# A change to a kernel

A Trainium2 kernel in raw Bass. Each change is traced through the code before it is run; then its result is given, and at the end why.

## The inputs

From the reference program:

~~~python
D_MODEL = 1024
BATCH = 1
SEQ = 256
DEPTH = 2
ATT_HEAD_DIM = D_MODEL // 16
FOX_HEADS = 4
MLSTM_HEADS = 4
MLSTM_HEAD_DIM = D_MODEL // 8
MOBA_HEADS = 4
FOX_W = FOX_HEADS * ATT_HEAD_DIM
MLSTM_W = MLSTM_HEADS * MLSTM_HEAD_DIM
MOBA_W = MOBA_HEADS * ATT_HEAD_DIM
MIX_W = FOX_W + MLSTM_W + MOBA_W
IN_SPLITS = [FOX_W, FOX_W, FOX_W, FOX_HEADS,
             MLSTM_W, MLSTM_W, MLSTM_W, MLSTM_HEADS, MLSTM_HEADS, MLSTM_W,
             MOBA_W, MOBA_W, MOBA_W]
IN_W = sum(IN_SPLITS)
ROPE_DIM = ATT_HEAD_DIM // 4
ROPE_THETA = 500000.0
Q_BLOCK = 128
MLSTM_CHUNK = 128
CONV_WIDTH = 4
MOBA_BLOCK = 256
MOBA_TOPK = 3
N_GROUPS = 4
EXPERTS_PER_GROUP = 8
N_EXPERTS = N_GROUPS * EXPERTS_PER_GROUP
EXPERT_TOPK = 2
D_EXPERT = 512
MOE_BLOCK = 128
ALPHA = (2 * DEPTH) ** 0.25
BETA = (8 * DEPTH) ** -0.25
EPS = 1e-5
kernel_name = 'hymba_fox_mlstm_moba_hmoe_deepnorm'
_drawn_inputs = setup_inputs
def setup_inputs(seed: int = 0) -> dict:
    key = jax.random.key(seed)
    ks = jax.random.split(key, 24)
    nrm = lambda k, shape, scale: jax.random.normal(k, shape, jnp.float32) * scale
    L, D = DEPTH, D_MODEL
    return {
        'x': nrm(ks[0], (BATCH, SEQ, D), 1.0),
        'positions': jnp.broadcast_to(jnp.arange(SEQ, dtype=jnp.int32)[None, :], (BATCH, SEQ)),
        'w_in': nrm(ks[1], (L, D, IN_W), D ** -0.5),
        'b_fox_f': 1.0 + nrm(ks[2], (L, FOX_HEADS), 0.1),
        'b_mlstm_i': nrm(ks[3], (L, MLSTM_HEADS), 0.1),
        'b_mlstm_f': 3.0 + nrm(ks[4], (L, MLSTM_HEADS), 0.5),
        'conv_w': nrm(ks[5], (L, CONV_WIDTH, 2 * MLSTM_W), CONV_WIDTH ** -0.5),
        'g_fox': 1.0 + nrm(ks[6], (L, FOX_W), 0.1),
        'g_mlstm': 1.0 + nrm(ks[7], (L, MLSTM_W), 0.1),
        'g_moba': 1.0 + nrm(ks[8], (L, MOBA_W), 0.1),
        'w_out': nrm(ks[9], (L, MIX_W, D), MIX_W ** -0.5 * BETA),
        'ln1_g': 1.0 + nrm(ks[10], (L, D), 0.1),
        'ln1_b': nrm(ks[11], (L, D), 0.02),
        'w_grp': nrm(ks[12], (L, D, N_GROUPS), D ** -0.5),
        'b_grp': nrm(ks[13], (L, N_GROUPS), 0.01),
        'w_exp_router': nrm(ks[14], (L, D, N_GROUPS, EXPERTS_PER_GROUP), D ** -0.5),
        'b_exp_router': nrm(ks[15], (L, N_GROUPS, EXPERTS_PER_GROUP), 0.01),
        'w_gate': nrm(ks[16], (L, N_EXPERTS, D, D_EXPERT), D ** -0.5),
        'w_up': nrm(ks[17], (L, N_EXPERTS, D, D_EXPERT), D ** -0.5),
        'w_down': nrm(ks[18], (L, N_EXPERTS, D_EXPERT, D), D_EXPERT ** -0.5 * BETA),
        'ln2_g': 1.0 + nrm(ks[19], (L, D), 0.1),
        'ln2_b': nrm(ks[20], (L, D), 0.02),
    }
def setup_inputs(seed=0):
    import zlib
    import numpy as np
    out = dict(_drawn_inputs(seed))
    spreads = {}
    factors = {'b_fox_f': 3.953, 'b_mlstm_i': 64.0, 'b_grp': 39.542, 'b_exp_router': 15.067}
    for name, (base, spread) in spreads.items():
        noise = np.random.default_rng([zlib.crc32(name.encode()), seed]).standard_normal(out[name].shape)
        drawn = base * np.exp(spread * noise) if base else spread * noise
        out[name] = jnp.asarray(drawn.astype(out[name].dtype))
    for name, factor in factors.items():
        out[name] = (out[name] * factor).astype(out[name].dtype)
    return out
~~~

## The kernel

This version passes the check below. Parts that the changes do not touch are left out, as marked.

~~~python
from contextlib import ExitStack
import math
import concourse.bass as bass
from concourse import mybir
ALU = mybir.AluOpType
ACT = mybir.ActivationFunctionType
F32 = mybir.dt.float32
BF16 = mybir.dt.bfloat16
I32 = mybir.dt.int32
AXX = mybir.AxisListType.X
P = 128
SEQ, D, DEPTH = 256, 1024, 2
TT = SEQ // P
KT = D // P
FH, FD = 4, 64
MH, MD = 4, 128
CONV = 4
ROPE_HALF = 8
NG, EG, NE, DE = 4, 8, 32, 512
FT = DE // P
SLOTS = 64
EXTRA = 8
FIRST, BODY, UNITS = 5, 10, 5
ENTRIES = NE + 2 * BODY
WIDE = 2 * SEQ + SLOTS
SEGMENTS = 2 * SEQ // P
ALPHA = (2 * DEPTH) ** 0.25
EPS = 1e-5
BIG = 1e30
CH = 512
NCHUNK = 10
HEADS = 2 * FH + MH
SLOT_OF = [6, 7, 0, 1, 2, 3, 4, 5, 6, 7]
GROUPS, DONE, PAIRS, FINAL = ENTRIES, ENTRIES + 1, ENTRIES + 2, ENTRIES + 3
COLS = [[(0, 512)], [(512, 772), (2308, 2316)], [(2828, 3340)], [(3340, 3596)], [(772, 1284)],
        [(1284, 1796)], [(1796, 2308)], [(2316, 2828)]]
DVE_READ = [1, 2, 3, 4, 5, 6, 7, 7]
ACT_READ = [1, 2, 3, 4, 4, 4, 5, 6]
PAR_DMAS = 15
LANDING = [0, 2, 1, 3, 4, 6, 5, 7]
SOFT_K, MLSTM_K = [0, 6, 1, 7], [2, 4, 3, 5]
GCOL, LN1, LN2, PRM = 32, 40, 56, 72
class Steps:
    def __init__(self, eng, sem, base):
        self.eng, self.sem, self.base, self.n = eng, sem, base, 0
    def __call__(self, ins):
        self.n += 1
        ins.then_inc(self.sem, 1)
        self.eng.wait_ge(self.sem, self.base + self.n)
def kind(j):
    return "fox" if j < FH else "moba" if j < 2 * FH else "mlstm"
def width(j):
    return MD if kind(j) == "mlstm" else FD
def column(j):
    if kind(j) == "fox":
        return j * FD
    if kind(j) == "mlstm":
        return FH * FD + (j - 2 * FH) * MD
    return FH * FD + MH * MD + (j - FH) * FD
def load_at(i):
    r, what = divmod(i, 3)
    return ((r + 1, "gate"), (r, "down"), (r + 1, "up"))[what]
def soft_up_to(j):
    return min(j + 1, 2 * FH)
def mlstm_up_to(j):
    return max(j + 1 - 2 * FH, 0)
def mixer_order():
    between = {(2, 1): ["cum"], (2, 2): ["cat"], (3, 2): [0], (4, 0): [1, "ropeq"], (4, 1): ["ropek", 2],
               (4, 2): [3], (4, 3): [4], (5, 0): [5], (5, 1): [6], (5, 2): [7], (6, 2): [8], (6, 3): [9],
               (7, 0): [10], (7, 1): [11], (7, 2): [12], (7, 3): [13]}
    taps = {4: (3,), 5: (2,), 6: (1,), 7: (0,)}
    for c in range(8):
        for part in range(4):
            yield "proj", c, part
            for e in between.get((c, part), ()):
                yield ("att", e, 0) if isinstance(e, int) else (e, 0, 0)
                for tap in taps.get(e, ()):
                    yield "conv", 0, tap
        if c == 5:
            for tap in range(CONV - 1, -1, -1):
                yield "conv", 1, tap
WARM_START, WARM_NORM, WARM_COPY, WARM_CHOOSE = 20, 24, 8, 8
SOFT, MLS = soft_up_to(HEADS - 1), mlstm_up_to(HEADS - 1)
DVE_LAYER_STEPS = 107
DVE_PAIR_STEPS = 2
ACT_LAYER_STEPS = 1
POOL_LAYER_STEPS = 2
def build(nc, A, out):
    ctx = ExitStack()
    with ctx:
        def sb(name, shape, dt=F32):
            return ctx.enter_context(nc.sbuf_tensor(name, shape, dt))
        def sem(name):
            return ctx.enter_context(nc.semaphore(name))
        ring = sb("ring", [P, 2 * UNITS, KT * CH])
        x = sb("xres", [P, TT, D])
        arena = sb("arena", [P, KT * WIDE])
# ... lines 98 to 115 left out
        alpha_i = sb("alpha_i", [P, P])
# ... lines 117 to 123 left out
        ge = sb("ge", [P, 2, KT])
# ... lines 125 to 133 left out
        cw = sb("cw", [P, PRM])
        bias12 = lent[:, 7936:7948]
        rb36 = sb("rb36", [P, 36])
        wr = bufh[:, 0:KT * (NG + NE)].rearrange("p (k e) -> p k e", k=KT)
# ... lines 138 to 150 left out
        mv = sb("mv", [P, TT, 2])
        rstd = sb("rstd", [P, TT])
        nmr = sb("nmr", [P, TT])
# ... lines 154 to 192 left out
        xT = arena[:, 0:2048].rearrange("p (k t) -> p k t", k=KT)
# ... lines 194 to 214 left out
        PT = bufe[:, 0:768].rearrange("p (b n) -> p b n", b=2)
# ... lines 216 to 219 left out
        ps = [ctx.enter_context(nc.psum_tensor(f"ps{i}", [P, 512], F32)) for i in range(8)]
# ... lines 221 to 224 left out
        par_in, wr_in, ln_in, ln_unit = sem("par_in"), sem("wr_in"), sem("ln_in"), sem("ln_unit")
# ... lines 226 to 229 left out
        dve_step, act_step, pool_step = sem("dve_step"), sem("act_step"), sem("pool_step")
# ... lines 231 to 234 left out
        tr_dve, tr_act = sem("tr_dve"), sem("tr_act")
# ... lines 236 to 254 left out
        logits = sem("logits")
        gdiff, gexp, vdiff, vexp = sem("gdiff"), sem("gexp"), sem("vdiff"), sem("vexp")
# ... lines 257 to 264 left out
        windows_ready, hot_ready, tail_zero = sem("windows_ready"), sem("hot_ready"), sem("tail_zero")
        over_read = sem("over_read")
        gathered, xs_dve, xs_act, xg_ready = sem("gathered"), sem("xs_dve"), sem("xs_act"), sem("xg_ready")
        gate_used, up_used, down_used = sem("gate_used"), sem("up_used"), sem("down_used")
        low_used, last_half = sem("low_used"), sem("last_half")
        combined, silued, h_ready, h_tr, hT_ready = sem("combined"), sem("silued"), sem("h_ready"), sem("h_tr"), sem("hT_ready")
        wt_ready, y_dve, y_act = sem("wt_ready"), sem("y_dve"), sem("y_act")
        acc_done = sem("acc_done")
        out_sem = sem("out_sem")
        dve_held, act_held, pe_held, pool_held = sem("dve_held"), sem("act_held"), sem("pe_held"), sem("pool_held")
        gate_rows = nc.dram_tensor("gate_rows", (8, SEQ), F32).ap()
        block = ctx.enter_context(nc.Block())
        def bc(ap, shape):
            return ap.to_broadcast(shape)
        def slot(s, n=CH):
            return ring[:, s, 0:KT * n].rearrange("p (k n) -> p k n", k=KT)
        @block.sync
        def _(sp):
            with nc.allow_non_contiguous_dma(reason="256 positions"):
                sp.dma_start(pos_i[:, :], A["positions"][0].rearrange("(t p) -> p t", p=P)).then_inc(pos_in, 16)
            sp.dma_start(x[:, :, :], A["x"][0].rearrange("(t p) d -> p t d", p=P)).then_inc(x_in, 16)
            def load_chunk(l, c):
                s = slot(SLOT_OF[c])
                if c >= 8:
                    src = A["w_out"][l].rearrange("(k p) n -> p k n", k=KT)[:, :, (c - 8) * CH:(c - 7) * CH]
                    sp.dma_start(s[:, :, :], src).then_inc(chunk_in[c], 16)
                    return
                at = 0
                for a, b in COLS[c]:
                    src = A["w_in"][l].rearrange("(k p) n -> p k n", k=KT)[:, :, a:b]
                    sp.dma_start(s[:, :, at:at + b - a], src).then_inc(chunk_in[c], 16)
                    at += b - a
            def load_pair(l, u, part, e):
                w = {"gate": "w_gate", "up": "w_up", "down": "w_down"}[part]
                for q in range(2):
                    rows = slice(e[q], e[q] + 1) if isinstance(e[q], int) else bass.ds(e[q], 1)
                    src = A[w][l].rearrange("e (p k) n -> e p (k n)", p=P)[rows]
                    sp.dma_start(ring[:, 2 * u + q, :],
                                 src.rearrange("a p n -> (a p) n")).then_inc(expert_in[u], 16)
            def load_halves(l, u, part, e, low, high):
                for half, landed in ((0, low), (1, high)):
                    for q in range(2):
                        if part == "down":
                            src = A["w_down"][l].rearrange("e (p f) n -> e p f n", p=P)[bass.ds(e[q], 1)]
                            sp.dma_start(ring[:, 2 * u + q, :].rearrange("p (f n) -> p f n", f=FT)[:, :, half * CH:(half + 1) * CH],
                                         src.rearrange("a p f n -> (a p) f n")[:, :, half * CH:(half + 1) * CH]).then_inc(landed, 16)
                        else:
                            cols = slice(half * KT // 2 * CH, (half + 1) * KT // 2 * CH)
                            src = A["w_" + part][l].rearrange("e (p k) n -> e p (k n)", p=P)[bass.ds(e[q], 1)]
                            sp.dma_start(ring[:, 2 * u + q, cols], src.rearrange("a p n -> (a p) n")[:, cols]).then_inc(landed, 16)
# ... lines 315 to 318 left out
            for l in range(DEPTH):
# ... lines 320 to 352 left out
                def load_pieces(i, pieces, part_free, used, part_in):
                    r, part = load_at(i)
                    u = (i + 2) % UNITS
                    for j, (k0, k1) in enumerate(pieces):
# ... lines 357 to 361 left out
                        for q in range(2):
                            src = A["w_" + part][l].rearrange("e (p k) n -> e p (k n)", p=P)[2 * r + q]
                            sp.dma_start(ring[:, 2 * u + q, k0 * CH:k1 * CH], src[:, k0 * CH:k1 * CH]).then_inc(
                                expert_in[u] if last else part_in, 16)
                load_pieces(3, ((0, 1), (1, 2), (2, 4), (4, 8)), gate_part, gate_used, early_in)
# ... lines 367 to 389 left out
        def _(pool):
# ... lines 391 to 418 left out
            g.tensor_scalar(base_e[:, :], iota_e[:, :], float(SLOTS), None, ALU.mult)
            g.tensor_scalar(alpha_i[:, :], ident[:, :], ALPHA, None, ALU.mult).then_inc(consts_ready, 1)
            pool.wait_ge(trig, 2)
            for l in range(DEPTH):
# ... lines 423 to 430 left out
                def row(n):
                    g.tensor_tensor(masked[n % 2][:, 0:P], rowsb[:, n, 0:P], masks[:, 0:P], ALU.add)
                    g.tensor_tensor(masked[n % 2][:, P:3 * P], rowsb[:, n, :], masks[:, P:3 * P], ALU.add).then_inc(row_made, 1)
                pool.wait_ge(read_dve, 7 * l + DVE_READ[2])
                pool.wait_ge(read_act, 6 * l + ACT_READ[2])
                for tt in range(TT):
# ... lines 437 to 446 left out
                    pool.wait_ge(roped, 2 * l + tt + 1)
                def powers(n, of, to):
                    pool.wait_ge(var_ready, 6 * l + n + 1)
                    g.tensor_tensor(to, of, bc(mhalf[:, 0:1], of.shape) if len(of.shape) == 2 else
                                    bc(mhalf[:, :].unsqueeze(2), of.shape), ALU.pow).then_inc(rstd_ready, 1)
                def pick(r, dynamic, only=range(2)):
                    for q in only:
                        i = bass.ds(2 * dynamic + q, 1) if dynamic is not None else slice(2 * r + q, 2 * r + q + 1)
                        at = pool.value_load(tabw[0:1, i], min_val=0, max_val=2 * SEQ)
                        last = g.tensor_copy(xg[r % 2][q], xs[:, :, bass.ds(at, SLOTS)])
                    last.then_inc(xg_ready, 1)
                def segment_in(s):
                    pool.wait_ge(xs_dve, SEGMENTS * KT // 2 * l + KT // 2 * (s + 1))
                    pool.wait_ge(xs_act, SEGMENTS * KT // 2 * l + KT // 2 * (s + 1))
                def pick_rows():
# ... lines 462 to 465 left out
                    for k in range(0, KT, 2):
                        pool.wait_ge(xs_dve if k < KT // 2 else xs_act, SEGMENTS * KT // 2 * l + k % (KT // 2) + 2)
                        g.tensor_copy(xg[0][1][:, k:k + 2, :], xs[:, k:k + 2, bass.ds(at, SLOTS)]).then_inc(first_ready, 1)
                    pool.sem_inc(xg_ready, 1)
                    segment_in(1)
# ... lines 471 to 497 left out
                for q in range(2):
                    for tt in range(TT):
                        powers(2 + 2 * q + tt, mv[:, tt, 1:2], rstd[:, tt:tt + 1])
                    if q == 0:
                        pool.wait_ge(proj, NCHUNK * (l + 1))
                        g.iota(iota_fi, pattern=[[1, 2 * SEQ]], base=1, channel_multiplier=0).then_inc(iota_int, 1)
                        pool.wait_ge(iota_int, l + 1)
                        g.tensor_copy(iota_f, iota_fi).then_inc(iota_ready, 1)
                        pool.wait_ge(gathered, KT * l + 1)
                        pool.sem_inc(pool_held, 1)
                        g.memset(xs[:, :, 2 * SEQ:WIDE], 0.0).then_inc(tail_zero, 1)
                        pick_rows()
                assert st.n == POOL_LAYER_STEPS, st.n
        @block.scalar
        def _(act):
            a = nc.scalar
            def evac_tr(l, q):
                at = (LN2, LN1)[q]
                for b in (1, 3):
                    act.wait_ge(tr_bank, 12 * l + 8 * q + b + 1)
                    for k in (2 * b, 2 * b + 1):
                        a.activation(xT[:, k, :], ps[4 + b][:, (k % 2) * SEQ:(k % 2 + 1) * SEQ], ACT.Identity,
                                     bias=cw[:, at + KT + k:at + KT + k + 1], scale=cw[:, at + k:at + k + 1]).then_inc(tr_act, 1)
            act.wait_ge(ln_unit, 2)
            act.wait_ge(angles, 1)
            a.activation(sin[:, :, :], ang_s[:, :, :], ACT.Sin).then_inc(trig, 1)
            a.activation(cos[:, :, :], ang_c[:, :, :], ACT.Sin).then_inc(trig, 1)
            for l in range(DEPTH):
                st = Steps(act, act_step, l * ACT_LAYER_STEPS)
                evac_tr(l, 0)
                with nc.allow_non_contiguous_dma(reason="small parameters"):
                    act.dma_start(prm[0:GCOL, :], A["conv_w"][bass.ds(l, 1)].rearrange("a j (c p) -> (a j c) p", p=P)).then_inc(par_in, 16)
                    for i, n in enumerate(("b_fox_f", "b_mlstm_i", "b_mlstm_f")):
                        act.dma_start(bias12[:, 4 * i:4 * i + 4], A[n][bass.ds(l, 1)].to_broadcast([P, 4])).then_inc(par_in, 16)
                    for n, lo, hi in (("g_fox", GCOL, GCOL + 2), ("g_mlstm", GCOL + 2, GCOL + 6), ("g_moba", GCOL + 6, LN1),
                                      ("ln1_g", LN1, LN1 + 8), ("ln1_b", LN1 + 8, LN2), ("ln2_g", LN2, LN2 + 8), ("ln2_b", LN2 + 8, PRM)):
                        act.dma_start(prm[lo:hi, :], A[n][bass.ds(l, 1)].rearrange("a (k p) -> (a k) p", p=P)).then_inc(par_in, 16)
                    for i, n in enumerate(("ln1_g", "ln1_b")):
                        act.dma_start(ge[:, i, :], A[n][bass.ds(l, 1)].rearrange("a (p k) -> (a p) k", k=KT)).then_inc(par_in, 16)
                    act.dma_start(rb36[:, 0:NG], A["b_grp"][bass.ds(l, 1)].to_broadcast([P, NG])).then_inc(par_in, 16)
                    act.dma_start(rb36[:, NG:36], A["b_exp_router"][bass.ds(l, 1)].rearrange("a g e -> a (g e)").to_broadcast([P, NE])).then_inc(par_in, 16)
                act.sem_inc(par_issued, 1)
                def router_weights():
                    with nc.allow_non_contiguous_dma(reason="router weights by rows"):
                        act.dma_start(wr[:, :, 0:NG], A["w_grp"][bass.ds(l, 1)].rearrange("a (k p) g -> (a p) k g", k=KT)).then_inc(wr_in, 16)
                        act.dma_start(wr[:, :, NG:NG + NE], A["w_exp_router"][bass.ds(l, 1)].rearrange("a (k p) g e -> (a p) k (g e)", k=KT)).then_inc(wr_in, 16)
                def chunk(c):
                    act.wait_ge(proj, NCHUNK * l + c + 1)
                def finished(c):
                    if c in (4, 5):
                        return
                    chunk(c)
                    if c == 0:
                        a.activation(kf[:, :, :].rearrange("p c t -> p (c t)"), ps[1][:, :], ACT.Copy).then_inc(read_act, 1)
                    elif c == 1:
                        a.activation(v[:, 1, 0:256], ps[3][:, 0:256], ACT.Copy)
                        a.activation(z12[:, 1, :], ps[3][:, 256:268], ACT.Copy).then_inc(read_act, 1)
                        act.wait_ge(az_ready, l + 1)
                        st(a.activation(ls[:, :, :], az[:, :, :], ACT.Exp))
                        a.activation(az[:, :, :], ls[:, :, :], ACT.Ln, bias=1.0).then_inc(ln_ready, 1)
                    elif c == 2:
                        a.activation(bqk[:, 1, :], ps[1][:, :], ACT.Copy).then_inc(read_act, 1)
                    elif c == 3:
                        a.activation(v[:, 1, 768:1024], ps[3][:, 0:256], ACT.Copy).then_inc(read_act, 1)
                        router_weights()
                    elif c == 6:
                        a.activation(v[:, 1, 256:768], ps[1][:, :], ACT.Copy).then_inc(read_act, 1)
                    elif c == 7:
                        a.activation(sg[:, 0, :], ps[2][:, :], ACT.Sigmoid)
                        a.activation(sg[:, 1, :], ps[3][:, :], ACT.Sigmoid).then_inc(read_act, 1)
                def attend(it):
                    if it < HEADS:
                        j, b = it, it % 2
                        act.wait_ge(maxed, HEADS * l + j + 1)
                        if kind(j) == "mlstm":
# ... lines 573 to 575 left out
                            a.activation(em[:, j % 4, :], em[:, j % 4, :], ACT.Exp)
                            a.activation(Wm[:, P:3 * P], masked[b][:, P:3 * P], ACT.Exp, bias=nmx[:, j % 4, 1:2]).then_inc(wexp_done, 1)
                        else:
                            if j >= 2:
# ... lines 580 to 611 left out
                def copy_out(b, n):
                    act.wait_ge(tr_bank, 4 + 12 * l + n)
                    for k in (2 * b, 2 * b + 1):
                        a.activation(yT[:, k, :], ps[4 + b][:, k % 2 * SEQ:(k % 2 + 1) * SEQ], ACT.Copy,
                                     scale=cw[:, GCOL + k:GCOL + k + 1]).then_inc(tr_act, 1)
                for tt in range(TT):
                    act.wait_ge(y_gated, 2 * l + tt + 1)
                    for j in range(2 * FH, HEADS):
                        last = a.activation(junk_m[:, tt, (j - 2 * FH) * MD:(j - 2 * FH + 1) * MD], y[:, tt, column(j):column(j) + MD], ACT.Square,
                                            accum_out=ms[:, tt, j:j + 1])
                last.then_inc(squared, 1)
                copy_out(3, 2)
                copy_out(1, 3)
                def normalise(q):
                    for tt in range(TT if q == 0 or l < DEPTH - 1 else 1):
                        act.wait_ge(stats_ready, 4 * l + 2 * q + tt + 1)
                        for half in range(TT - tt):
                            last = a.activation(x[:, tt, half * CH:(half + 1) * CH], ps[2 * half + tt][:, :], ACT.Identity,
                                                bias=nmr[:, tt:tt + 1], scale=rstd[:, tt:tt + 1])
                        last.then_inc(normed, 1)
                normalise(0)
                evac_tr(l, 1)
                act.wait_ge(gdiff, l + 1)
                a.activation(e4[:, :, :], d4[:, :, :], ACT.Exp).then_inc(gexp, 1)
                act.wait_ge(vdiff, l + 1)
                a.activation(ex[:, :, :], dd[:, :, :], ACT.Exp).then_inc(vexp, 1)
                def rows_in(s):
                    act.wait_ge(gathered, 2 * SEGMENTS * l + 2 * s + 2)
                    for k in range(KT // 2, KT):
                        a.activation(xs[:, k, s * P:(s + 1) * P], ps[7][:, k % 4 * P:(k % 4 + 1) * P], ACT.Identity,
                                     bias=ge[:, 1, k:k + 1], scale=ge[:, 0, k:k + 1]).then_inc(xs_act, 1)
                rows_in(0)
                act.wait_ge(table_ready, l + 1)
# ... lines 645 to 653 left out
                def pair(n):
                    act.wait_ge(gate_used, n + 2)
                    act.wait_ge(h_ready, n + 1)
                    a.activation(sil, ps[4][:, :], ACT.Silu).then_inc(silued, 1)
                    act.wait_ge(down_used, n + 1)
                    a.activation(ym[:, CH:2 * CH], ps[7][:, :], ACT.Copy).then_inc(y_act, 1)
                for i in range(2):
                    pair(act.snap(done + i))
# ... lines 662 to 665 left out
                act.wait_ge(down_used, end)
                a.activation(ym[:, CH:2 * CH], ps[7][:, :], ACT.Copy).then_inc(y_act, 1)
                normalise(1)
                assert st.n == ACT_LAYER_STEPS, st.n
        @block.vector
        def _(dve):
            d = nc.vector
            st = Steps(dve, dve_setup, 0)
            for i in range(2):
                d.memset(cw[:, LN2 + KT * i:LN2 + KT * (i + 1)], 1.0 - i).then_inc(ln_unit, 1)
            dve.wait_ge(ln_unit, 2)
            dve.wait_ge(pos_in, 16)
# ... lines 678 to 685 left out
            st(d.tensor_scalar(kk[:, :, :], ang[:, :, :], 1 / (2 * math.pi), None, ALU.mult))
            st(d.tensor_scalar(kk[:, :, :], kk[:, :, :], magic, None, ALU.add))
            st(d.tensor_scalar(kk[:, :, :], kk[:, :, :], magic, None, ALU.subtract))
            for c in (c1, c2, c3):
                st(d.scalar_tensor_tensor(ang[:, :, :], kk[:, :, :], -c, ang[:, :, :], ALU.mult, ALU.add))
            pi = 3.1415925
            d.tensor_scalar(ang_s[:, :, :], ang[:, :, :], pi, -pi, ALU.min, ALU.max)
            st(d.tensor_scalar(ang_c[:, :, :], ang[:, :, :], math.pi / 2, None, ALU.add))
            st(d.tensor_scalar(kk[:, :, :], ang_c[:, :, :], math.pi, -2 * math.pi, ALU.is_gt, ALU.mult))
            st(d.tensor_tensor(ang_c[:, :, :], ang_c[:, :, :], kk[:, :, :], ALU.add))
            d.tensor_scalar(ang_c[:, :, :], ang_c[:, :, :], pi, -pi, ALU.min, ALU.max).then_inc(angles, 1)
            def evac_tr(l, q):
                at = (LN2, LN1)[q]
                for b in (0, 2):
                    dve.wait_ge(tr_bank, 12 * l + 8 * q + b + 1)
                    for k in (2 * b, 2 * b + 1):
                        d.tensor_scalar(xT[:, k, :], ps[4 + b][:, (k % 2) * SEQ:(k % 2 + 1) * SEQ],
                                        cw[:, at + k:at + k + 1], cw[:, at + KT + k:at + KT + k + 1],
                                        ALU.mult, ALU.add).then_inc(tr_dve, 1)
            for l in range(DEPTH):
                st = Steps(dve, dve_step, l * DVE_LAYER_STEPS)
                evac_tr(l, 0)
                dve.wait_ge(consts_ready, 1)
                def chunk(c):
                    dve.wait_ge(proj, NCHUNK * l + c + 1)
                def conv(q, j):
                    back = CONV - 1 - j
                    if back == 0:
                        chunk(4 + q)
                    for c in range(MH):
                        u = ps[2 * q + c // 2][:, (c % 2) * SEQ:(c % 2 + 1) * SEQ]
                        w = cw[:, j * 8 + 4 * q + c:j * 8 + 4 * q + c + 1]
                        o = qkm[:, 4 * q + c, :]
                        if back == 0:
# ... lines 720 to 727 left out
                def finished(c):
                    if c in (0, 1, 2, 3, 6):
                        chunk(c)
                    if c == 0:
                        u = ps[0][:, :].rearrange("p (c t) -> p c t", c=2)
                        d.tensor_scalar(qf[:, :, :], u, FD ** -0.5, None, ALU.mult).then_inc(read_dve, 1)
                    elif c == 1:
                        d.tensor_copy(v[:, 0, 0:256], ps[2][:, 0:256])
                        d.tensor_copy(z12[:, 0, :], ps[2][:, 256:268]).then_inc(read_dve, 1)
                        gates()
                    elif c == 2:
                        d.tensor_copy(bqk[:, 0, :], ps[0][:, :]).then_inc(read_dve, 1)
                    elif c == 3:
                        d.tensor_copy(v[:, 0, 768:1024], ps[2][:, 0:256]).then_inc(read_dve, 1)
                    elif c == 6:
                        d.tensor_copy(v[:, 0, 256:768], ps[0][:, :]).then_inc(read_dve, 1)
                def gates():
# ... lines 745 to 753 left out
                    dve.wait_ge(cw_tr, l + 1)
                    d.tensor_copy(cw[:, :], ps[7][:, 384:384 + PRM]).then_inc(cw_ready, 1)
                    dve.wait_ge(cw_ready, l + 1)
                    dve.wait_ge(ln_ready, l + 1)
# ... lines 758 to 806 left out
                def mean_squares(h0, h1, w):
                    last = d.tensor_scalar(ms[:, :, h0:h1], ms[:, :, h0:h1], 1.0 / w, EPS, ALU.mult, ALU.add)
                    last.then_inc(var_ready, 1)
                def scale_heads(tt, a0, a1, w, h0):
                    u = y[:, tt, a0:a1].rearrange("p (h w) -> p h w", w=w)
                    return d.tensor_tensor(u, u, bc(ms[:, tt, h0:h0 + 4].unsqueeze(2), [P, 4, w]), ALU.mult)
# ... lines 813 to 853 left out
                for b in (2,):
                    dve.wait_ge(tr_bank, 4 + 12 * l + 4)
                    d.tensor_scalar(yT[:, 2 * b, :], ps[4 + b][:, 0:SEQ], cw[:, GCOL + 2 * b:GCOL + 2 * b + 1], None,
                                    ALU.mult).then_inc(tr_dve, 1)
                    d.tensor_scalar(yT[:, 2 * b + 1, :], ps[4 + b][:, SEQ:2 * SEQ], cw[:, GCOL + 2 * b + 1:GCOL + 2 * b + 2],
                                    None, ALU.mult).then_inc(tr_dve, 1)
                def layer_norm(q, ready):
                    for half, tt in ((0, 0), (0, 1), (1, 0), (1, 1)):
                        ready(tt, half)
                        last = d.bn_stats(bns[:, tt, half, :], ps[2 * half + tt][:, :])
                        if half == 1:
                            st(last)
                            dve.sem_inc(dve_held, 1)
                            st(d.bn_aggr(mv[:, tt, :], bns[:, tt, :, :].rearrange("p a b -> p (a b)")))
                            d.tensor_scalar(mv[:, tt, 1:2], mv[:, tt, 1:2], EPS, None, ALU.add).then_inc(var_ready, 1)
                            dve.wait_ge(rstd_ready, 6 * l + 2 * q + tt + 3)
                            d.scalar_tensor_tensor(nmr[:, tt:tt + 1], mv[:, tt, 0:1], -1.0, rstd[:, tt:tt + 1],
                                                   ALU.mult, ALU.mult).then_inc(stats_ready, 1)
                            if tt == 1:
                                d.tensor_scalar(x[:, tt, CH:D], ps[2 + tt][:, :], mv[:, tt, 0:1], rstd[:, tt:tt + 1],
                                                ALU.subtract, ALU.mult).then_inc(normed_right, 1)
                def mixed(tt, half):
                    if tt == 0:
                        dve.wait_ge(mix_half, 2 * l + half + 1)
                    else:
                        dve.wait_ge(proj, NCHUNK * l + 9 + half)
                layer_norm(0, mixed)
                evac_tr(l, 1)
                dve.wait_ge(logits, l + 1)
                st(d.tensor_tensor(lg[:, :, :], ps[3][:, 0:128].rearrange("p (t n) -> p t n", t=TT)[:, :, 0:36],
                                   bc(rb36[:, :].unsqueeze(1), [P, TT, 36]), ALU.add))
                st(d.tensor_reduce(gmx[:, :, :], lg[:, :, 0:NG], AXX, ALU.max))
                d.tensor_tensor(d4[:, :, :], lg[:, :, 0:NG], bc(gmx[:, :, :], [P, TT, NG]), ALU.subtract).then_inc(gdiff, 1)
                st(d.tensor_tensor(g4[:, :, :], lg[:, :, 0:NG], bc(gmx[:, :, :], [P, TT, NG]), ALU.is_equal))
                st(d.tensor_tensor(g4[:, :, :], g4[:, :, :], bc(desc[:, 0:NG].unsqueeze(1), [P, TT, NG]), ALU.mult))
                st(d.tensor_reduce(r1[:, :, :], g4[:, :, :], AXX, ALU.max))
                st(d.tensor_tensor(g4[:, :, :], g4[:, :, :], bc(r1[:, :, :], [P, TT, NG]), ALU.is_equal))
                st(d.tensor_scalar(g4[:, :, :], g4[:, :, :], -1.0, BIG, ALU.add, ALU.mult))
                for tt in range(TT):
                    last = d.tensor_tensor(emk[:, tt, :].rearrange("p (g e) -> p g e", g=NG),
                                           lg[:, tt, NG:36].rearrange("p (g e) -> p g e", g=NG),
                                           bc(g4[:, tt, :].unsqueeze(2), [P, NG, EG]), ALU.add)
# ... lines 896 to 938 left out
                def rows_in(s):
                    dve.wait_ge(gathered, 2 * SEGMENTS * l + 2 * s + 1)
                    for k in range(KT // 2):
                        d.tensor_scalar(xs[:, k, s * P:(s + 1) * P], ps[6][:, k * P:(k + 1) * P], ge[:, 0, k:k + 1],
                                        ge[:, 1, k:k + 1], ALU.mult, ALU.add).then_inc(xs_dve, 1)
                rows_in(0)
                for k in range(2):
# ... lines 946 to 1004 left out
                def pair(n):
# ... lines 1006 to 1016 left out
                    dve.wait_ge(low_used, n + 1)
                    d.tensor_copy(ym[:, 0:CH], ps[6][:, :]).then_inc(y_dve, 1)
                    assert sp_.n == DVE_PAIR_STEPS, sp_.n
                for i in range(2):
# ... lines 1021 to 1024 left out
                def moments(tt, half):
                    dve.wait_ge(acc_done, 4 * l + 2 * tt + half + 1)
                    return d.bn_stats(bns[:, tt, half, :], ps[2 * half + tt][:, :])
                def variance(tt):
                    st(d.bn_aggr(mv[:, tt, :], bns[:, tt, :, :].rearrange("p a b -> p (a b)")))
                    d.tensor_scalar(mv[:, tt, 1:2], mv[:, tt, 1:2], EPS, None, ALU.add).then_inc(var_ready, 1)
                def shift(tt):
                    dve.wait_ge(rstd_ready, 6 * l + tt + 5)
                    d.scalar_tensor_tensor(nmr[:, tt:tt + 1], mv[:, tt, 0:1], -1.0, rstd[:, tt:tt + 1],
                                           ALU.mult, ALU.mult).then_inc(stats_ready, 1)
# ... lines 1035 to 1064 left out
        @block.tensor
        def _(pe):
            t = nc.tensor
            def keep_warm(bank, n, cols=CH, at=0):
                for _ in range(n):
                    t.matmul(ps[bank][:, at:at + cols], identb[:, :], bc(identb[:, 0:1], [P, cols]), start=True, stop=True)
            def transpose_rows(src, ready, n, idle=0, right=0):
                for tt in range(TT):
                    if tt == 1:
                        keep_warm(4, idle, P, P)
                    pe.wait_ge(ready, n + tt)
                    for k in range(KT):
                        if right and (tt, k) == (1, KT // 2):
                            pe.wait_ge(normed_right, right)
                        last = t.transpose(ps[4 + k // 2][:, (k % 2) * SEQ + tt * P:(k % 2) * SEQ + (tt + 1) * P],
                                           src[:, tt, k * P:(k + 1) * P], ident[:, :])
                        if tt == TT - 1 and k % 2:
                            last.then_inc(tr_bank, 1)
            pe.wait_ge(ident_ready, 1)
            keep_warm(0, WARM_START)
            pe.wait_ge(x_in, 16)
            for l in range(DEPTH):
                def copied(k, n):
                    second = k // 4 if n != 1 or k // 2 % 2 == 0 else 1 - k // 4
                    pe.wait_ge((tr_dve, tr_act)[k // 2 % 2], 12 * l + 4 * n + 2 * second + k % 2 + 1)
                def project(c, part):
                    if part == 0:
# ... lines 1092 to 1138 left out
                def mlstm_scores(j):
                    if j == 2 * FH:
                        pe.wait_ge(silu_done, 2 * l + 2)
                        pe.wait_ge(taken, SOFT * (l + 1))
                    else:
                        pe.wait_ge(prod_done, MLS * l + mlstm_up_to(j - 1))
                    h = j - 2 * FH
                    for tt, (o, keys) in enumerate(blocks):
                        last = t.matmul(ps[4][:, o], qkm[:, h, tt * P:(tt + 1) * P], qkm[:, MH + h, keys], start=True, stop=True)
                    last.then_inc(scored, 1)
# ... lines 1149 to 1182 left out
                def rope_blocks(o):
                    for c in range(2):
                        for tt in range(TT):
                            last = t.transpose(ps[7][:, c * SEQ + tt * P:c * SEQ + (tt + 1) * P],
                                               bqk[:, tt, o + c * P:o + (c + 1) * P], ident[:, :])
                    last.then_inc(rope_tr, 1)
                for what, n, part in mixer_order():
# ... lines 1190 to 1197 left out
                    elif what == "cum":
                        pe.wait_ge(ls_ready, l + 1)
                        t.matmul(ps[7][:, 0:8], tri_incl[:, :], ls[:, 0, :], start=True, stop=True)
                        t.matmul(ps[7][:, 8:16], tri_incl[:, :], ls[:, 1, :], start=True, stop=False)
                        t.matmul(ps[7][:, 8:16], bc(ones[:, :], [P, P]), ls[:, 0, :], start=False, stop=True).then_inc(cum_done, 1)
                    elif what == "cat":
                        pe.wait_ge(gate_ready, l + 1)
                        for tt in range(TT):
                            last = t.matmul(ps[7][0:8, tt * P:(tt + 1) * P], gate8[:, tt, :], ident[:, :], start=True, stop=True)
                        last.then_inc(turned, 1)
                    elif what == "ropeq":
                        pe.wait_ge(roped, 2 * l + 2)
                        pe.wait_ge(taken, SOFT * l + 2)
                        rope_blocks(0)
                    elif what == "ropek":
                        pe.wait_ge(qb_ready, l + 1)
                        rope_blocks(2 * P)
                def residual(tt):
                    for k in range(KT):
                        t.matmul(ps[2 * (k // 4) + tt][:, (k % 4) * P:(k % 4 + 1) * P], xT[:, k, tt * P:(tt + 1) * P],
                                 alpha_i[:, :], start=(k % 4 == 0), stop=False)
                def turn_heads(heads, ready, n):
                    for tt in range(TT):
                        pe.wait_ge(ready, n + tt)
                        for k in sorted(heads):
                            last = t.transpose(ps[4 + k // 2][:, (k % 2) * SEQ + tt * P:(k % 2) * SEQ + (tt + 1) * P],
                                               y[:, tt, k * P:(k + 1) * P], ident[:, :])
                            if tt == TT - 1 and k % 2:
                                last.then_inc(tr_bank, 1)
                turn_heads(SOFT_K, soft_ready, 2 * l + 1)
                pe.wait_ge(read_dve, 7 * l + DVE_READ[7])
                pe.wait_ge(read_act, 6 * l + ACT_READ[7])
                residual(0)
                residual(1)
                for part in (0, 2):
                    project(8, part)
# ... lines 1234 to 1236 left out
                for c in (8, 9):
                    for part in (1, 3):
                        project(c, part)
                transpose_rows(x, normed, 4 * l + 3, WARM_NORM, right=2 * l + 1)
                keep_warm(3, WARM_COPY)
                pe.wait_ge(wr_in, 32 * (l + 1))
                for tt in range(TT):
                    for k in LANDING:
                        if tt == 0:
                            copied(k, 2)
                        last = t.matmul(ps[3][:, tt * 64:tt * 64 + NG + NE], xT[:, k, tt * P:(tt + 1) * P], wr[:, k, :],
                                        start=(k == 0), stop=(k == KT - 1))
                last.then_inc(logits, 1)
                residual(0)
                keep_warm(4, WARM_CHOOSE)
                pe.wait_ge(masks_ready, l + 1)
                t.matmul(ps[4][0:NE, 0:P], mall[:, 0, :], bc(ones[:, :], [P, P]), start=True, stop=False)
                t.matmul(ps[4][0:NE, 0:P], mall[:, 1, :], bc(ones[:, :], [P, P]), start=False, stop=True).then_inc(counts, 1)
                t.matmul(ps[5][:, 0:NE], tri_incl[:, :], mall[:, 0, :], start=True, stop=True)
                t.matmul(ps[5][:, NE:2 * NE], tri_incl[:, :], mall[:, 1, :], start=True, stop=False)
                t.matmul(ps[5][:, NE:2 * NE], bc(ones[:, :], [P, P]), mall[:, 0, :], start=False, stop=True).then_inc(counts, 1)
                pe.wait_ge(cnt_ready, l + 1)
                t.matmul(ps[6][:, 0:NE], cnts[:, :], tri65[:, 0:NE], start=True, stop=True)
                t.matmul(ps[6][:, NE:2 * NE], excess[:, :], tri65[:, 0:NE], start=True, stop=False)
                t.matmul(ps[6][:, NE:2 * NE], cnts[:, :], bc(tri65[:, 2 * NE:2 * NE + 1], [NE, NE]), start=False, stop=True)
                t.matmul(ps[7][:, 0:NE], tri_incl[:, :], mall[:, 0, :], start=True, stop=False)
                t.matmul(ps[7][:, 0:NE], cnts[:, :], tri65[:, 0:NE], start=False, stop=True)
                t.matmul(ps[7][:, NE:2 * NE], tri_incl[:, :], mall[:, 1, :], start=True, stop=False)
                t.matmul(ps[7][:, NE:2 * NE], bc(ones[:, :], [P, P]), mall[:, 0, :], start=False, stop=False)
                t.matmul(ps[7][:, NE:2 * NE], cnts[:, :], tri65[:, 0:NE], start=False, stop=True).then_inc(starts_ps, 1)
                residual(1)
                def gather(s):
                    pe.wait_ge(hot_ready, 2 * l + (1 if s == 0 else 2))
                    for k in range(KT):
                        for tt in range(TT):
                            last = t.matmul(ps[6 + k // 4][:, k % 4 * P:(k % 4 + 1) * P], x[:, tt, k:D:KT],
                                            hot[:, tt, s * P:(s + 1) * P], start=(tt == 0), stop=(tt == TT - 1))
                        if k % 4 == 3:
                            last.then_inc(gathered, 1)
                gather(0)
                pe.wait_ge(novt_ready, l + 1)
                t.matmul(ps[5][:, 0:2 * NE + 1], novt[:, :], tri65[:, :], start=True, stop=True).then_inc(over_ps, 1)
                pe.wait_ge(windows_ready, l + 1)
                pe.sem_inc(pe_held, 1)
                over = pe.value_load(tabw[0:1, ENTRIES:ENTRIES + 1], min_val=0, max_val=DEPTH)
                def add_rows(n):
                    pe.wait_ge(wt_ready, n + (l + 2))
                    for half, made in ((0, y_dve), (1, y_act)):
                        pe.wait_ge(made, n + (l + 2))
                        for tt in range(TT):
                            last = t.matmul(ps[2 * half + tt][:, :], wt[:, tt * P:(tt + 1) * P], ym[:, half * CH:(half + 1) * CH],
                                            start=False, stop=False)
                    last.then_inc(combined, 1)
                def combine_last(n):
                    pe.wait_ge(wt_ready, n + l + 1)
                    for tt in range(TT):
                        for half, made in ((0, y_dve), (1, y_act)):
                            if tt == 0:
                                pe.wait_ge(made, n + l + 1)
                            t.matmul(ps[2 * half + tt][:, :], wt[:, tt * P:(tt + 1) * P], ym[:, half * CH:(half + 1) * CH],
                                     start=False, stop=True).then_inc(acc_done, 1)
                def arrived(gg, i):
                    pe.wait_ge(expert_in[i % UNITS], gg * 192 + 32 * (i // UNITS + 1 + l * (9 + (i % UNITS < 3))))
                def spread(bank, i, rows, copied=False, freed=(), part=None, rest=None):
                    for k in range(KT):
                        if rest is not None and k == KT // 2:
                            rest()
                        if copied and k % 2 == 0:
                            pe.wait_ge(first_ready, KT // 2 * l + k // 2 + 1)
                        for q in range(2):
                            last = t.matmul(ps[bank][64 * q:64 * q + 64, :], rows[q][:, k, 0:SLOTS],
                                            slot(2 * (i % UNITS) + q)[:, k, :], start=(k == 0), stop=(k == KT - 1))
                        if k in freed:
                            last.then_inc(part, 1)
                    return last
                def turn(n):
                    pe.wait_ge(h_ready, n + 1)
                    for f in range(FT):
                        last = t.transpose(ps[5][:, f * P:(f + 1) * P], hid[:, f:DE:FT], ident[:, :])
                    last.then_inc(h_tr, 1)
                def down(n, i, rest=None):
                    pe.wait_ge(hT_ready, n + 1)
                    for half in range(2):
                        if half == 1 and rest is not None:
                            rest()
                        for f in range(FT):
                            for q in range(2):
                                w = ring[:, 2 * (i % UNITS) + q, :].rearrange("p (f n) -> p f n", f=FT)
                                last = t.matmul(ps[6 + half][64 * q:64 * q + 64, :], hT[:, f, 64 * q:64 * q + 64],
                                                w[:, f, half * CH:(half + 1) * CH], start=(f == 0), stop=(f == FT - 1))
                        last.then_inc((low_used, down_used)[half], 1)
# ... lines 1328 to 1332 left out
                    def landed(i, part):
                        if fine:
                            pe.wait_ge(low_in[part], gg * 32 + 32 * (l + 1))
                            return lambda: arrived(gg, i)
                        arrived(gg, i)
                        return None
# ... lines 1339 to 1391 left out
_INS = ['x', 'positions', 'w_in', 'b_fox_f', 'b_mlstm_i', 'b_mlstm_f', 'conv_w', 'g_fox', 'g_mlstm', 'g_moba',
        'w_out', 'ln1_g', 'ln1_b', 'w_grp', 'b_grp', 'w_exp_router', 'b_exp_router', 'w_gate', 'w_up', 'w_down',
        'ln2_g', 'ln2_b']
def kernel(**inputs):
# ... lines 1396 to 1401 left out
    for name in _INS:
        a = _np.ascontiguousarray(inputs[name])
        arrays[f"in_{name}_dram"] = a
        args[name] = nc.dram_tensor(f"in_{name}_dram", a.shape, _mybir.dt.from_np(a.dtype), kind="ExternalInput").ap()
    out = nc.dram_tensor("out_0_dram", (1, SEQ, D), _mybir.dt.float32, kind="ExternalOutput").ap()
# ... lines 1407 to 1410 left out
~~~

## The check

Each version is built for the chip and then run in the instruction-level simulator with its race detector on. The run must end, and the outputs must be finite and agree with the reference within bounds. A version can fail by a data race, a semaphore race, a deadlock, NaN or inf, wrong values, a read of memory that it has not written, or a refusal by the build. The simulator fills memory that was never written with NaN and refuses most reads of bytes that still belong to an earlier tile.

## Change 1, to the kernel above

~~~diff
--- before.py
+++ after.py
@@ -79,7 +79,7 @@
         if c == 5:
             for tap in range(CONV - 1, -1, -1):
                 yield "conv", 1, tap
-WARM_START, WARM_NORM, WARM_COPY, WARM_CHOOSE = 20, 24, 8, 8
+WARM_START, WARM_NORM, WARM_COPY = 20, 24, 8
 SOFT, MLS = soft_up_to(HEADS - 1), mlstm_up_to(HEADS - 1)
 DVE_LAYER_STEPS = 107
 DVE_PAIR_STEPS = 2
@@ -274,6 +274,12 @@
         dve_held, act_held, pe_held, pool_held = sem("dve_held"), sem("act_held"), sem("pe_held"), sem("pool_held")
         gate_rows = nc.dram_tensor("gate_rows", (8, SEQ), F32).ap()
         block = ctx.enter_context(nc.Block())
+        def by_slice(tt, half):
+            return x[:, tt, :].rearrange("q (k p) -> q p k", k=KT)[:, half * P // 2:(half + 1) * P // 2, :]
+        def affine(q, i, k):
+            return ge[:, i, k:k + 1] if q == 1 else cw[:, LN2 + i * KT + k:LN2 + i * KT + k + 1]
+        def in_order(bank):
+            return ps[bank][:, :].rearrange("q (p k) -> q p k", k=KT)
         def bc(ap, shape):
             return ap.to_broadcast(shape)
         def slot(s, n=CH):
@@ -512,12 +518,11 @@
         def _(act):
             a = nc.scalar
             def evac_tr(l, q):
-                at = (LN2, LN1)[q]
                 for b in (1, 3):
                     act.wait_ge(tr_bank, 12 * l + 8 * q + b + 1)
                     for k in (2 * b, 2 * b + 1):
                         a.activation(xT[:, k, :], ps[4 + b][:, (k % 2) * SEQ:(k % 2 + 1) * SEQ], ACT.Identity,
-                                     bias=cw[:, at + KT + k:at + KT + k + 1], scale=cw[:, at + k:at + k + 1]).then_inc(tr_act, 1)
+                                     bias=affine(q, 1, k), scale=affine(q, 0, k)).then_inc(tr_act, 1)
             act.wait_ge(ln_unit, 2)
             act.wait_ge(angles, 1)
             a.activation(sin[:, :, :], ang_s[:, :, :], ACT.Sin).then_inc(trig, 1)
@@ -539,8 +544,8 @@
                 act.sem_inc(par_issued, 1)
                 def router_weights():
                     with nc.allow_non_contiguous_dma(reason="router weights by rows"):
-                        act.dma_start(wr[:, :, 0:NG], A["w_grp"][bass.ds(l, 1)].rearrange("a (k p) g -> (a p) k g", k=KT)).then_inc(wr_in, 16)
-                        act.dma_start(wr[:, :, NG:NG + NE], A["w_exp_router"][bass.ds(l, 1)].rearrange("a (k p) g e -> (a p) k (g e)", k=KT)).then_inc(wr_in, 16)
+                        act.dma_start(wr[:, :, 0:NG], A["w_grp"][bass.ds(l, 1)].rearrange("a (p k) g -> (a p) k g", k=KT)).then_inc(wr_in, 16)
+                        act.dma_start(wr[:, :, NG:NG + NE], A["w_exp_router"][bass.ds(l, 1)].rearrange("a (p k) g e -> (a p) k (g e)", k=KT)).then_inc(wr_in, 16)
                 def chunk(c):
                     act.wait_ge(proj, NCHUNK * l + c + 1)
                 def finished(c):
@@ -626,8 +631,9 @@
                     for tt in range(TT if q == 0 or l < DEPTH - 1 else 1):
                         act.wait_ge(stats_ready, 4 * l + 2 * q + tt + 1)
                         for half in range(TT - tt):
-                            last = a.activation(x[:, tt, half * CH:(half + 1) * CH], ps[2 * half + tt][:, :], ACT.Identity,
-                                                bias=nmr[:, tt:tt + 1], scale=rstd[:, tt:tt + 1])
+                            to, of = ((by_slice(tt, half), in_order(2 * half + tt)) if q == 0 else
+                                      (x[:, tt, half * CH:(half + 1) * CH], ps[2 * half + tt][:, :]))
+                            last = a.activation(to, of, ACT.Identity, bias=nmr[:, tt:tt + 1], scale=rstd[:, tt:tt + 1])
                         last.then_inc(normed, 1)
                 normalise(0)
                 evac_tr(l, 1)
@@ -695,12 +701,11 @@
             st(d.tensor_tensor(ang_c[:, :, :], ang_c[:, :, :], kk[:, :, :], ALU.add))
             d.tensor_scalar(ang_c[:, :, :], ang_c[:, :, :], pi, -pi, ALU.min, ALU.max).then_inc(angles, 1)
             def evac_tr(l, q):
-                at = (LN2, LN1)[q]
                 for b in (0, 2):
                     dve.wait_ge(tr_bank, 12 * l + 8 * q + b + 1)
                     for k in (2 * b, 2 * b + 1):
                         d.tensor_scalar(xT[:, k, :], ps[4 + b][:, (k % 2) * SEQ:(k % 2 + 1) * SEQ],
-                                        cw[:, at + k:at + k + 1], cw[:, at + KT + k:at + KT + k + 1],
+                                        affine(q, 0, k), affine(q, 1, k),
                                         ALU.mult, ALU.add).then_inc(tr_dve, 1)
             for l in range(DEPTH):
                 st = Steps(dve, dve_step, l * DVE_LAYER_STEPS)
@@ -870,7 +875,7 @@
                             d.scalar_tensor_tensor(nmr[:, tt:tt + 1], mv[:, tt, 0:1], -1.0, rstd[:, tt:tt + 1],
                                                    ALU.mult, ALU.mult).then_inc(stats_ready, 1)
                             if tt == 1:
-                                d.tensor_scalar(x[:, tt, CH:D], ps[2 + tt][:, :], mv[:, tt, 0:1], rstd[:, tt:tt + 1],
+                                d.tensor_scalar(by_slice(tt, 1), in_order(2 + tt), mv[:, tt, 0:1], rstd[:, tt:tt + 1],
                                                 ALU.subtract, ALU.mult).then_inc(normed_right, 1)
                 def mixed(tt, half):
                     if tt == 0:
@@ -1074,7 +1079,7 @@
                         keep_warm(4, idle, P, P)
                     pe.wait_ge(ready, n + tt)
                     for k in range(KT):
-                        if right and (tt, k) == (1, KT // 2):
+                        if right and (tt, k) == (1, 0 if right % 2 == 1 else KT // 2):
                             pe.wait_ge(normed_right, right)
                         last = t.transpose(ps[4 + k // 2][:, (k % 2) * SEQ + tt * P:(k % 2) * SEQ + (tt + 1) * P],
                                            src[:, tt, k * P:(k + 1) * P], ident[:, :])
@@ -1216,6 +1221,11 @@
                     for k in range(KT):
                         t.matmul(ps[2 * (k // 4) + tt][:, (k % 4) * P:(k % 4 + 1) * P], xT[:, k, tt * P:(tt + 1) * P],
                                  alpha_i[:, :], start=(k % 4 == 0), stop=False)
+                def residual_rows(tt, slices):
+                    for k in slices:
+                        for half in range(2):
+                            t.matmul(ps[2 * half + tt][:, k:CH:KT], xT[:, k, tt * P:(tt + 1) * P],
+                                     alpha_i[:, half * P // 2:(half + 1) * P // 2], start=(k == 0), stop=False)
                 def turn_heads(heads, ready, n):
                     for tt in range(TT):
                         pe.wait_ge(ready, n + tt)
@@ -1247,8 +1257,8 @@
                         last = t.matmul(ps[3][:, tt * 64:tt * 64 + NG + NE], xT[:, k, tt * P:(tt + 1) * P], wr[:, k, :],
                                         start=(k == 0), stop=(k == KT - 1))
                 last.then_inc(logits, 1)
-                residual(0)
-                keep_warm(4, WARM_CHOOSE)
+                residual_rows(0, range(KT))
+                residual_rows(1, range(2))
                 pe.wait_ge(masks_ready, l + 1)
                 t.matmul(ps[4][0:NE, 0:P], mall[:, 0, :], bc(ones[:, :], [P, P]), start=True, stop=False)
                 t.matmul(ps[4][0:NE, 0:P], mall[:, 1, :], bc(ones[:, :], [P, P]), start=False, stop=True).then_inc(counts, 1)
@@ -1264,12 +1274,12 @@
                 t.matmul(ps[7][:, NE:2 * NE], tri_incl[:, :], mall[:, 1, :], start=True, stop=False)
                 t.matmul(ps[7][:, NE:2 * NE], bc(ones[:, :], [P, P]), mall[:, 0, :], start=False, stop=False)
                 t.matmul(ps[7][:, NE:2 * NE], cnts[:, :], tri65[:, 0:NE], start=False, stop=True).then_inc(starts_ps, 1)
-                residual(1)
+                residual_rows(1, range(2, KT))
                 def gather(s):
                     pe.wait_ge(hot_ready, 2 * l + (1 if s == 0 else 2))
                     for k in range(KT):
                         for tt in range(TT):
-                            last = t.matmul(ps[6 + k // 4][:, k % 4 * P:(k % 4 + 1) * P], x[:, tt, k:D:KT],
+                            last = t.matmul(ps[6 + k // 4][:, k % 4 * P:(k % 4 + 1) * P], x[:, tt, k * P:(k + 1) * P],
                                             hot[:, tt, s * P:(s + 1) * P], start=(tt == 0), stop=(tt == TT - 1))
                         if k % 4 == 3:
                             last.then_inc(gathered, 1)
~~~

### Trace

1. The diff, hunk by hunk.
- `WARM_CHOOSE` goes away.
- New views: `by_slice` (part of `x`), `affine` (`ge` or `cw`), `in_order` (a PSUM bank read as 64 x 8).
- ACT `evac_tr`: bias and scale come from `affine`.
- `router_weights`: `wr` is loaded by `(p k)` instead of `(k p)`.
- ACT `normalise`: for q = 0 it writes `by_slice` from `in_order`.
- DVE `evac_tr`: the same operand change.
- DVE `layer_norm`: the tt = 1 right half writes `by_slice(1, 1)` from bank 3.
- `transpose_rows`: the `normed_right` wait moves to k = 0 for odd `right`.
- New `residual_rows`: strided columns of banks `2 * half + tt`.
- After `logits`: `residual(0)` and eight warm matmuls in bank 4 become `residual_rows(0, range(KT))` and `residual_rows(1, range(2))`.
- `residual(1)` after `starts_ps` becomes `residual_rows(1, range(2, KT))`.
- `gather`: `x[:, tt, k:D:KT]` becomes `x[:, tt, k * P:(k + 1) * P]`.

2. Feature order in `x`. Bank column c = 8p + k of `in_order` carries feature 512 * half + 8p + k. `by_slice` puts it at column 128k + 64 * half + p. So slice k, position p' = 64 * half + p, holds feature 8p' + k. For half = 1, p = 63, k = 7 that is feature 1023 at column 1023. Both views are [128, 64, 8], with the partition in dim 0. The order is consistent.

3. Do two engines overlap in `x[:, 1, :]`? ACT at tt = 1 runs `range(TT - tt)`, so half 0 only: columns 128k to 128k + 63. DVE writes columns 128k + 64 to 128k + 127. These are disjoint bytes. ACT reads bank 1, DVE bank 3. At tt = 0 ACT writes both halves, and slice 0 is whole at `normed`. No overlap exists.

4. Does PE read `x` too early? Slice 0 of tt = 1 now contains DVE output. The call passes `right=2 * l + 1`, giving 1 and 3, both odd, so `pe.wait_ge(normed_right, right)` comes at (1, 0). ACT's part is covered by `pe.wait_ge(ready, n + tt)`. The moved wait closes it.

5. Scales. After the transpose, `xT[p, k, :]` is feature 8p + k. `ge` is loaded by `"a (p k) -> (a p) k"`, so `ge[p, i, k]` matches, with i = 0 gain and i = 1 bias. ACT passes bias `affine(q, 1, k)` and scale `affine(q, 0, k)`; DVE multiplies by index 0 and adds index 1. For q = 0, `affine` gives `cw[LN2 + k]` and `cw[LN2 + KT + k]`, as earlier.

6. Has `ge` landed before its earlier read? `par_in` takes 1 + 3 + 7 + 2 + 2 = 15 DMAs, equal to `PAR_DMAS`. The wait on it is in lines left out. The printed `cw_tr` wait shows that `prm` has been consumed before `cw` is used, but the exact count awaited is not printed. No fault is shown here; a small doubt stays.

7. Router. `wr[p, k]` now holds the row 8p + k, the same feature as `xT[p, k]`. Shapes are unchanged, and two DMAs still give 32 per layer against `32 * (l + 1)`. The logits sum over the same 1024 features.

8. `gather`: column 128k + p is feature 8p + k, exactly what `k:D:KT` picked out of the old layout. `rows_in` then uses `ge[:, i, k:k + 1]`, which agrees.

9. `residual_rows` values. With alpha_i columns 64 * half to 64 * half + 63, column j of the product is ALPHA times feature 8(64 * half + j) + k, and it lands at column k + 8j of bank `2 * half + tt`. The last is 7 + 504 = 511. `k:CH:KT` has 64 columns, equal to the 64 moving columns.

10. Written bits. The PSUM page of the Trainium skill says that `first_mm` clears the bits of the whole 2 KiB bank over the quadrants written, and that a strided output sets bits only on its columns. At k = 0 `start=True` clears and writes columns 0, 8, ..., 504. For k = 1 to 7 the bits are clear, so the product overwrites. After k = 7 all 512 columns are set and `add_rows` accumulates. Splitting tt = 1 into k = 0, 1 and k = 2 to 7 keeps this, as nothing printed between writes banks 1 or 3: counts use banks 4 and 5, starts 6 and 7.

11. Banks 0 and 2, overwritten by `residual_rows(0, ...)`: their readers are `bn_stats` and ACT's tt = 0 normalisation. PE has passed `normed`, which follows `stats_ready`. They are closed by that wait. Bank 1: ACT's tt = 1 read ends before the second `normed`, also waited for.

12. Bank 3. `residual_rows(1, range(2))` with half = 1 writes `ps[2 * 1 + 1]`, that is `ps[3]`. The logits were just put there: `t.matmul(ps[3][:, tt * 64:tt * 64 + NG + NE], ...)`, then `last.then_inc(logits, 1)`. DVE does `dve.wait_ge(logits, l + 1)` and reads `ps[3][:, 0:128]`, columns 0 to 35 of each 64, into `lg`. Does PE wait for this read before overwriting?

13. PE's sequence after `logits` at l = 0: 16 matmuls in banks 0 and 2, without a wait; then k = 0, half 0 into bank 1; then k = 0, half 1 into bank 3 at columns 0, 8, ..., 504 with `start=True`; then k = 1 at columns 1, 9, .... The first wait is `pe.wait_ge(masks_ready, l + 1)`, after those four matmuls. Columns 0, 1, 8, 9, ..., 64, 65, ... are among those DVE reads.

14. Does an earlier wait cover it? `copied(k, 2)` and `normed_right` concern events before the logits exist, so they cannot order a DVE read that itself starts on `logits`. The program before the change had only `residual(0)` (banks 0 and 2) and bank 4 warming in that gap; `residual(1)` stood behind `masks_ready` and `cnt_ready`, which DVE reaches after `lg` is made. The move of two slices forward loses that order.

15. The 16 earlier matmuls give DVE time but no order. The PSUM page also states that a TensorE write and a VectorE read of one bank and quadrant at once is a collision. If PE came first, the router would read ALPHA times residual values as logits. The pair of accesses is unordered in both layers.

16. Remaining places. Bank 4 without the warm matmuls: `counts` starts with `start=True`, and `copied` has covered every evacuation for all eight k. `WARM_CHOOSE` has no other printed use. `residual_rows(1, range(2, KT))` stands behind `cnt_ready`, thus after the `lg` read.

17. Weighing. The layout change is consistent throughout, and the `ge` arrival is only unseen. The certain fault is the unordered pair on `ps[3]`: DVE reading logits against PE's k = 0 and k = 1 residual slices of tt = 1. It exists on every schedule and comes in layer 0, before any output can be compared. The forecast is a report of a data race on PSUM bank 3.

Verdict before the run: it fails with a data race (chance of passing: 4 in 100).

### Result

The version failed with a data race.

~~~text
PsumBankConflict: PSUM bank conflict (core 0): PE WRITE(ps3) and the earlier DVE READ(ps3) both use PSUM bank 3, partitions 0-31, and nothing orders them: the earlier instruction is DVE instruction #192 and engine PE is only synchronized with DVE instructions through #191.
Prior Instruction I-4306 : DVE TensorTensor wait:S[logits]>=1 out=[dt.float32@bufr_set:[[1024, 128], [1, 72]]] in=[dt.float32@ps3_set:[[512, 128], [64, 2], [1, 36]], dt.float32@rb36_set:[[36, 128], [0, 2], [1, 36]]] op=AluOpType.add  update:S[dve_step]++1
Current Instruction I-5841 :  PE Matmult out=[dt.float32@ps3_set:[[512, 128], [8, 64]]] in=[dt.float32@alpha_i_set+64:[[128, 128], [1, 64]], dt.float32@arena_set+128:[[4608, 128], [1, 128]]] start_tensor_calc=True stop_tensor_calc=False tile_size=(128, 128) tile_position=(0, 0) 
~~~

## Trying a fix

Steps 12 to 15 found this fault: the prior DVE I-4306, instruction #192, which waits for `logits` and reads `ps3` into `lg`, is unordered with PE's I-5841, a `residual_rows` write of 64 columns at step 8. PE needs proof of that read before slices 0 and 1; `gdiff`, raised behind its `st` wait, supplies it.

~~~diff
--- before.py
+++ after.py
@@ -1259,4 +1259,5 @@
                 last.then_inc(logits, 1)
                 residual_rows(0, range(KT))
+                pe.wait_ge(gdiff, l + 1)
                 residual_rows(1, range(2))
                 pe.wait_ge(masks_ready, l + 1)
~~~

DVE raises `gdiff` once per layer, after the `st` waits of the `lg` read and the maximum, so `l + 1` orders that read before both writes of bank 3. DVE needs nothing from PE between `logits` and `gdiff`, hence no deadlock; the next increment follows the counted one. The remaining risk is a second fault hidden behind the first, such as `layer_norm` being called with q = 1 in left-out lines, where its new layout would be wrong; separate `moments` and `shift` make that unlikely. Chance of passing: 86 in 100.

The patched version passed the check.

The patched version passed the check, which confirms the order on bank 3; it was not run on a chip. The patch cures the fault. It orders slightly more than the fault needs: `gdiff` also waits for the maximum and the subtraction, and the half 0 writes to bank 1 are held although they need no such wait. The forecast's view of `layer_norm` with q = 1 is a guess at left-out lines.

## Why change 1 failed

The rule that decides the case is in the message and on the PSUM page of the Trainium skill: two engines on one bank and quadrant must be ordered. Before the change, `residual(1)` had that order from `masks_ready` and `cnt_ready`. By that page, overlapping accesses on a chip raise `PSUM_COLLISION` and mostly spoil the read, and a PE write that came first would replace logits. The 16 matmuls may hide it in time but order nothing (not run).

The trace in hindsight. The forecast was right. Steps 12 to 14 decided it, and they hold.

The recounts agree: 16 matmuls come first, four more sit before `masks_ready`, DVE reads columns 0 to 35 and 64 to 99, and 15 DMAs match `PAR_DMAS`.

Step 6 rested on left-out lines for the `par_in` wait. The patched version keeps the same `ge` reads and the whole new layout, so in the check that doubt and the value questions of steps 2 to 10 are settled, as is the removal of the warm matmuls in step 16. No second fault was named.

To carry over. When matmuls are moved ahead of a wait, list every bank each one writes, over all values of `half` and `tt`. For each bank, find the wait that orders the write after the last read or write by another engine; matmuls issued in between are delay, not order.
